# A change to a kernel

A Trainium2 kernel in raw Bass. Each change is traced through the code before it is run; then its result is given, and at the end why.

## The inputs

From the reference program:

~~~python
D_MODEL = 1024
BATCH = 1
SEQ = 512
DEPTH = 1
DEC_BATCH = 1
DEC_SEQ = 64
PAST_LEN = 512
CHUNK = 64
N_META = 16
HEAD_DIM = 64
A_HEADS = 4
B_HEADS = 8
A_WIDTH = A_HEADS * 2 * HEAD_DIM
B_WIDTH = B_HEADS * HEAD_DIM
MIX_WIDTH = A_WIDTH + B_WIDTH
QKV_WIDTH = 3 * MIX_WIDTH
ROT_DIM = HEAD_DIM // 4
ROPE_THETA = 500000.0
Q_BLOCK = 128
N_KEYS = 128
N_EXPERTS = N_KEYS * N_KEYS
PEER_HEADS = 8
PEER_TOPK = 16
D_KEY = 256
TOKEN_BLOCK = 256
EPS = 1e-6
NEG_BIG = -1e30
kernel_name = 'hybrid_diffattn_stickbreak_peer_stream'
_drawn_inputs = setup_inputs
def setup_inputs(seed: int = 0) -> dict:
    key = jax.random.key(seed)
    ks = jax.random.split(key, 19)
    nrm = lambda k, shape, scale=1.0: jax.random.normal(k, shape, jnp.float32) * scale
    t_cache = N_META + PAST_LEN
    return {
        'x_prompt': nrm(ks[0], (BATCH, SEQ, D_MODEL)),
        'x_sample': nrm(ks[1], (DEC_BATCH, DEC_SEQ, D_MODEL)),
        'cache_a_k': nrm(ks[2], (DEPTH, DEC_BATCH, t_cache, A_HEADS, 2 * HEAD_DIM)),
        'cache_a_v': nrm(ks[3], (DEPTH, DEC_BATCH, t_cache, A_HEADS, 2 * HEAD_DIM)),
        'cache_b_k': nrm(ks[4], (DEPTH, DEC_BATCH, t_cache, B_HEADS, HEAD_DIM)),
        'cache_b_v': nrm(ks[5], (DEPTH, DEC_BATCH, t_cache, B_HEADS, HEAD_DIM)),
        'meta_tokens': nrm(ks[6], (N_META, D_MODEL)),
        'g_attn': 1.0 + nrm(ks[7], (DEPTH, D_MODEL), 0.02),
        'w_qkv': nrm(ks[8], (DEPTH, D_MODEL, QKV_WIDTH), D_MODEL ** -0.5),
        'diff_lambda': nrm(ks[9], (DEPTH, 4, HEAD_DIM), 0.1),
        'a_norm_g': 1.0 + nrm(ks[10], (DEPTH, 2 * HEAD_DIM), 0.02),
        'b_norm_g': 1.0 + nrm(ks[11], (DEPTH, HEAD_DIM), 0.02),
        'w_o': nrm(ks[12], (DEPTH, MIX_WIDTH, D_MODEL), MIX_WIDTH ** -0.5),
        'g_ffn': 1.0 + nrm(ks[13], (DEPTH, D_MODEL), 0.02),
        'w_peer_q': nrm(ks[14], (DEPTH, D_MODEL, PEER_HEADS * D_KEY), D_MODEL ** -0.5),
        'peer_sub_keys': nrm(ks[15], (DEPTH, 2, N_KEYS, D_KEY // 2), (D_KEY // 2) ** -0.5),
        'peer_u': nrm(ks[16], (DEPTH, N_EXPERTS, D_MODEL), D_MODEL ** -0.5),
        'peer_v': nrm(ks[17], (DEPTH, N_EXPERTS, D_MODEL), PEER_HEADS ** -0.5),
        'g_final': 1.0 + nrm(ks[18], (D_MODEL,), 0.02),
    }
def setup_inputs(seed=0):
    import zlib
    import numpy as np
    out = dict(_drawn_inputs(seed))
    spreads = {}
    factors = {'diff_lambda': 3.393,
     'a_norm_g': 3.286,
     'b_norm_g': 3.03,
     'g_ffn': 8.462,
     'g_final': 8.307}
    for name, (base, spread) in spreads.items():
        noise = np.random.default_rng([zlib.crc32(name.encode()), seed]).standard_normal(out[name].shape)
        drawn = base * np.exp(spread * noise) if base else spread * noise
        out[name] = __import__('jax').numpy.asarray(drawn.astype(out[name].dtype))
    for name, factor in factors.items():
        out[name] = (out[name] * factor).astype(out[name].dtype)
    return out
~~~

## The kernel

This version passes the check below. Parts that the changes do not touch are left out, as marked.

~~~python
from contextlib import ExitStack
import numpy as np
import concourse.bass as bass
from concourse import mybir
F32 = mybir.dt.float32
F32R = mybir.dt.float32r
U32 = mybir.dt.uint32
ALU = mybir.AluOpType
ACT = mybir.ActivationFunctionType
AX_X = mybir.AxisListType.X
P = 128
D = 1024
KC = D // P
N_META, SEQ, DEC, PAST = 16, 512, 64, 512
HD = 64
AH, BH = 4, 8
KP = N_META + SEQ
T = KP + DEC
TQ = SEQ + DEC
HQ = TQ // 2
HT = T // 2
# ... lines 22 to 24 left out
SCALE = HD ** -0.5
NEG = -1e30
LOWEST = -3.0e38
N_QKV, N_WO, N_PQ = 24, 8, 16
B_WO = N_QKV
B_PQ = B_WO + N_WO
# ... lines 31 to 39 stand in the diff
NG_A, NG_B = 128, 64
HEADS, TOPK = 8, 16
PAIRS = HEADS * TOPK
# ... lines 43 to 89 left out
STORED = N_EXP - KEPT
V_TILES = [*range(N_EXP - KEPT // 2, N_EXP), *range(STORED, N_EXP - KEPT // 2), *range(STORED)]
C_ID, C_TRI, C_ONE, C_SEL, C_TWO, C_MASK, C_NEG, C_IOTA = (P * n for n in range(8))
C_IOTA16 = 8 * P
C_EPS = C_IOTA16 + TOPK
C_W = C_EPS + 1
N_HEADS = AH + BH
# ... lines 97 to 100 left out
Q_FROM = [0, 112, 240, 368, 496]
# ... lines 102 to 112 left out
N_BP = N_BU // 2
B_LAG = 2
PROBS = 4
# ... lines 116 to 121 stand in the diff
A_MAPS = [4, 2, 2, 1]
def a_maps(s):
    return s // 4 * sum(A_MAPS) + sum(A_MAPS[:s % 4])
def mean_tile(c):
    return A_AT + 4 * c + 5
# ... lines 127 to 132 left out
def bass_hybrid_step(nc, x_t, consts, tables, gains, lam_p, cache_k, cache_v, cache_vt, w_tiles, sub_keys,
# ... lines 134 to 137 left out
    with ExitStack() as ctx:
        base = [16512]
        def at(name, shape, dt, off):
            return nc.alloc_sbuf_tensor_at(name, shape, dt, offset=off)
# ... lines 142 to 147 left out
        def sem(name):
            return ctx.enter_context(nc.semaphore(name))
        xh_off = base[0]
# ... lines 151 to 157 left out
        stat = fixed("stat", [P, 16])
# ... lines 159 to 164 left out
        m0_hi = fixed("m0_hi", [P, KC, T], F32R)
        m0_lo = fixed("m0_lo", [P, KC, T], F32R)
        region = base[0]
        assert region <= 229344 - 121472
        off = region
        qkv = at("qkv", [P, 24, T], F32, off)
# ... lines 171 to 177 stand in the diff
        norm_off = off
        off += 4 * 4096
        k_cache = at("k_cache", [P, 8, T], F32, off)
# ... lines 181 to 187 stand in the diff
        nrs = at("nrs", [P, T], F32, norm_off + 2 * T * 4)
        ntmp = at("ntmp", [P, 2, T], F32, norm_off + 4 * T * 4)
        sq_sum = at("sq_sum", [P, T], F32, norm_off + 3 * T * 4)
        n1_off = region + 24 * T * 4
        nsq1 = at("nsq1", [P, 2, T], F32, n1_off)
        sq_sum1 = at("sq_sum1", [P, T], F32, n1_off + 2 * T * 4)
        nrs1 = at("nrs1", [P, 8], F32, n1_off + 3 * T * 4)
        off = m0_off
# ... lines 196 to 199 left out
                off += LOG_BUFS[u] * 2 * U_COLS[u] * 4
        assert off <= region
        wt_a = at("wt_a", [P, 5, P], F32, xh_off)
# ... lines 203 to 208 stand in the diff
        md_lo = at("md_lo", [P, KC, ND], F32R, region + KC * ND * 4)
        ring_off = [region + 2 * KC * ND * 4 + 4096 * k for k in range(3)] + [m0_off + 4096 * k for k in range(4)]
        ring = [at(f"ring{k}", [P, D], F32, ring_off[k]) for k in range(RING_V)]
        raw_u = [raw[:, 0], raw[:, 1]] + [at(f"raw{k}", [P, KC, P], F32, m0_off + 8192 + 4096 * (k - 2))[:] for k in (2, 3)]
        mq_hi = at("mq_hi", [P, KC, TQ], F32R, m0_off)
        mq_lo = at("mq_lo", [P, KC, TQ], F32R, m0_off + KC * TQ * 4)
# ... lines 215 to 230 left out
        off = norm_off + 6 * T * 4
# ... lines 232 to 277 left out
        ss = at("ss", [P, 16], F32, xh_off + 16384)
        ps = ctx.enter_context(nc.psum_tensor("ps", [P, 8, 512], F32))
# ... lines 280 to 282 left out
        ones, sel = cst[:, C_ONE:C_ONE + P], cst[:, C_SEL:C_SEL + N_HEADS * KC]
        two = cst[:, C_TWO:C_TWO + HD]
        negm, iota = cst[:, C_NEG:C_NEG + P], cst[:, C_IOTA:C_IOTA + P]
        iota16, eps = cst[:, C_IOTA16:C_IOTA16 + TOPK], cst[:, C_EPS:C_EPS + 1]
# ... lines 287 to 293 stand in the diff
        half_done = sem("half_done")
        free_qkv, free_wo, free_pq = sem("free_qkv"), sem("free_wo"), sem("free_pq")
        norm_sems = {n: {k: sem(f"{n}_{k}") for k in ("sq", "added", "sum", "std", "rs", "x", "hi", "lo") if k != no}
                     for n, no in (("n1", "x"), ("n2", "rs"))}
# ... lines 298 to 301 left out
        rope_step, rope_done = sem("rope_step"), sem("rope_done")
        lam_in_s = sem("lam_in_s")
        samples_copied = sem("samples_copied")
# ... lines 305 to 311 left out
        ak_stored, bkv_stored = sem("ak_stored"), sem("bkv_stored")
        av_stored = [sem(f"av_stored{h}") for h in range(AH)]
# ... lines 314 to 338 left out
        MULT, ADD, SUB = ALU.mult, ALU.add, ALU.subtract
# ... lines 340 to 369 left out
        def _(sp):
# ... lines 371 to 375 left out
            def load_tile(n):
                sp.wait_ge(w_split, n + 1)
                w = QKV_TILES[n] if n < N_QKV else n
# ... lines 379 to 382 left out
                    load_tile(0)
            def move_out(p):
                w = QKV_TILES[p]
# ... lines 386 to 398 stand in the diff
                    sp.dma_start(kv_out[w // 4 - 2][:, w % 4, :], qkv[:, w, :]).then_inc(bkv_stored, 16)
            for n in range(1, N_QKV + 2):
                load_tile(n)
# ... lines 402 to 498 left out
            for n, (b, m) in enumerate(FIN):
# ... lines 500 to 503 left out
        def _(pool):
            pool.wait_ge(x_in[KC - 1], 16)
            pool.dma_start(lam_in[:], lam_p.partition_broadcast(P)).then_inc(lam_in_s, 16)
            pool.dma_start(tab[:], tables).then_inc(tables_in, 16)
# ... lines 508 to 532 stand in the diff
                    nc.gpsimd.tensor_copy(k_cache[:, 4 + c, KP:T], qkv[:, w, KP:T]).then_inc(samples_copied, 1)
            pool.wait_ge(bkv_stored, 16 * 8)
            pool.wait_ge(ak_stored, 16 * 4)
            pool.wait_ge(half_done, 4 + 2 * B_PQ)
            pool.dma_start(subk[:], sub_keys).then_inc(subk_in, 16)
            pool.wait_ge(norm_sems["n2"]["lo"], KC)
            pool.dma_start(g_bc[:], g_rows[0, :].partition_broadcast(P)).then_inc(bc_in, 16)
            for s, (table, blk, k) in enumerate(OPS):
# ... lines 541 to 553 left out
        def _(pe):
            pe.sem_inc(half_done, 4)
            def tile(n, slot, bank, hi, lo, col, width, ready, chunk=None, beside=None):
                pe.wait_ge(w_split, n + 3)
                for h in range(2):
                    ready(h)
                    c0 = col + h * width
                    m = 0
                    for kc in range(KC):
                        if chunk is not None and h == 0:
                            chunk(kc)
                        for w, x in ((w_hi, hi), (w_hi, lo), (w_lo, hi)):
                            mm = nc.tensor.matmul(ps[:, bank + h, 0:width], w[:, slot, kc, :],
                                                  x[:, kc, c0:c0 + width], start=(m == 0), stop=(m == 23))
                            m += 1
                            if m == 24:
                                mm.then_inc(half_done, 1)
                            if beside is not None:
                                beside(24 * h + m - 1)
            def spread(name, bank, w, r, factor):
                for b in range(5):
                    m = min(P, w - P * b)
                    o = 512 * bank + P * b
                    mm = nc.tensor.matmul(psf[:, o:o + m], factor(b, m), ident[0:m, 0:m], start=True, stop=True)
# ... lines 578 to 588 stand in the diff
                w = (8 if c < 4 else 16) + c
                pe.wait_ge(free_qkv, evicted(w))
                if c or tail:
                    pe.wait_ge(vt_taken, 2 * c + tail)
                if n > A_AT:
                    pe.wait_ge(nm_ln, 2 * len([j for j in range(AH) if mean_tile(j) < n + tail]))
                    pe.wait_ge(a_prob, a_maps(min(NA, n - A_AT)))
                if not tail:
                    for kt in range(4):
                        mm = nc.tensor.transpose(ps[:, 5, kt * P:(kt + 1) * P], qkv[:, w, kt * P:(kt + 1) * P], ident)
                else:
                    pe.wait_ge(caches_in, 48)
                    pe.wait_ge(samples_copied, samples_upto(w))
                    nc.tensor.transpose(ps[0:80, 5, 0:P], qkv[:, w, 512:T], ident)
                    mm = nc.tensor.transpose(ps[0:80, 5, P:2 * P], vs_t[:, c, :], ident)
                mm.then_inc(vt_done, 1)
            def a_scores(s):
                h, kind = s // 4, s % 4
                if s == 0:
# ... lines 608 to 614 stand in the diff
                    pe.wait_ge(nm_ln, 2 * h)
                if kind == 3:
                    pe.wait_ge(caches_in, 48)
                    pe.wait_ge(samples_copied, samples_upto(4 + h))
                for i, o, w in A_SUB[kind]:
                    for b0 in range(0, w, 512):
                        n = min(512, w - b0)
                        for m in range(2):
                            r = slice(HD * m, HD * m + HD)
                            if kind < 3:
                                dst = ps[:, 2 + 2 * m + b0 // 512, o:o + n]
                                q, k = qkv[r, h, N_META + P * i:N_META + P * (i + 1)], qkv[r, 4 + h, b0:b0 + n]
                            else:
                                dst = ps[r, 2 + b0 // 512, 0:n]
# ... lines 629 to 632 left out
            def a_turn(s):
                kind, main = s % 4, A_MAIN[s % 4]
                pe.wait_ge(a_w, s + 1)
                if s:
                    pe.wait_ge(a_wt, s)
                    pe.wait_ge(a_out, s)
                    pe.wait_ge(nm_ln, 2 * len([c for c in range(AH) if mean_tile(c) <= A_AT + s]))
# ... lines 640 to 746 left out
            def b_values(first):
# ... lines 748 to 755 left out
                for g, (kind, kt, o, n) in enumerate(GROUPS[u]):
                    rows = K_ROWS[kt]
                    for idx in pair:
                        h = b_at(idx)[0]
                        r, vc = 64 * (h % 2), 512 + 64 * h
                        if kind == "s":
                            v = vb_cache[:, kt, 64 * h:64 * h + 64] if kt < 4 else v_nat[0:80, 5, vc:vc + 64]
                            dst, start = ps[r:r + 64, 7, 0:64], kt == 0
                        else:
                            v = v_nat[0:rows, kt, vc:vc + 64]
                            dst, start = ps[r:r + 64, 6, Q_FROM[kt]:512], kt == 4
                        mm = nc.tensor.matmul(dst, v, prob[0:rows, idx % PROBS, o:o + n], start=start, stop=True,
                                              skip_group_check=True)
                        if g == len(GROUPS[u]) - 1:
# ... lines 770 to 780 stand in the diff
                        a_scores(n - A_AT)
                    if i in (16, 42) and n in V_COLS:
                        turn_values(n, V_COLS[n], i // 42)
                    if i == 28 and 0 <= n - A_AT - 1 < NA:
                        a_values(n - A_AT - 1)
                    for c in range(AH):
                        if i == 22 and n == mean_tile(c):
                            pe.wait_ge(vt_taken, 2 * len([m for m in V_COLS if m <= n]) - (n in V_COLS))
                            pe.wait_ge(a_wt, min(NA, 4 * c + 5))
                            means(c, 5, 6)
                    if i == 30 and n == N_QKV - 2:
                        pe.wait_ge(b_consts, 1)
                        pe.wait_ge(caches_in, 48)
                        pe.wait_ge(samples_copied, samples_upto(16))
                        pe.wait_ge(free_qkv, evicted(12))
                        pe.wait_ge(a_prob, a_maps(NA))
                        pe.wait_ge(nm_ln, 2 * AH)
                        pe.wait_ge(vt_taken, 16)
# ... lines 799 to 811 stand in the diff
                    if j == 4 * (c - AH) + 9:
                        b_means(c, 0)
                if j < N_BP:
                    if j == 2:
                        pe.wait_ge(free_qkv, 2 * N_QKV)
                        pe.wait_ge(samples_copied, len(SAMPLED))
# ... lines 818 to 820 left out
                for c in range(AH, KC - 1):
                    if j == 4 * (c - AH) + 10:
# ... lines 823 to 859 left out
            for u in range(N_PQ):
                slot = u % 2
                pe.wait_ge(w_split, B_PQ + u + 3)
                for h in range(2):
                    pe.wait_ge(free_pq, 2 * u + h + 1)
                    for kc in range(KC):
                        if u == 0 and h == 0:
                            pe.wait_ge(mq_lo_done, kc + 1)
                        for j, (w, x) in enumerate(((w_hi, mq_hi), (w_hi, mq_lo), (w_lo, mq_hi))):
                            mm = nc.tensor.matmul(ps[:, 2 * slot + h, 0:HQ], w[:, slot, kc, :],
                                                  x[:, kc, h * HQ:(h + 1) * HQ],
# ... lines 871 to 877 stand in the diff
                        pe.wait_ge(rs_kept, 1)
                        for b in range(3):
                            mm = nc.tensor.matmul(ps[:, 7, P * b:P * b + P], rs_keep[:, b:b + 1].broadcast_to((P, P)),
                                                  ident, start=True, stop=True)
                        mm.then_inc(factored["n2"], 1)
# ... lines 883 to 885 left out
            pe.wait_ge(norm_sems["n2"]["lo"], KC)
# ... lines 887 to 959 left out
        def _(act):
# ... lines 961 to 966 left out
            n1 = norm_sems["n1"]
            for c in range(KC):
                act.wait_ge(x_in[c], 16)
                nc.scalar.mul(m0_hi[:, c, :], xh[:, c, :], gn[:, G_ATTN + c:G_ATTN + c + 1]).then_inc(n1["hi"], 1)
                if c == 1:
                    hi_part(0, 0, 1)
            for c in range(KC):
                if c >= 2:
                    act.wait_ge(n1["added"], c - 1)
                nc.scalar.square(nsq1[:, c % 2, :], xh[:, c, :]).then_inc(n1["sq"], 1)
                if c == 3:
# ... lines 978 to 984 stand in the diff
                act.wait_ge(vt_done, 2 * c + tail + 1)
                if not tail:
                    dst, src = v_nat[:, 0:4, P * c:P * c + P], ps[:, 5, 0:512]
                else:
                    dst, src = v_nat[0:80, 4:6, P * c:P * c + P], ps[0:80, 5, 0:2 * P]
                nc.scalar.copy(dst, src.rearrange("p (k c) -> p k c", c=P)).then_inc(vt_taken, 1)
            def a_exps(s):
# ... lines 992 to 994 left out
                if s % 4 == 3:
                    nc.scalar.activation(p_a[:, 0, :], psf[:, 1024:1024 + T], ACT.Exp, bias=stat[:, 0:1],
                                         accum_out=stat[:, 4:5]).then_inc(a_prob, 1)
                    return
                for t, (_, o, w) in enumerate(A_SUB[s % 4]):
                    for m in range(2):
                        k = 2 * t + m
                        nc.scalar.activation(p_a[:, m, o:o + w], ps_maps[:, m, o:o + w], ACT.Exp, bias=stat[:, k:k + 1],
                                             accum_out=stat[:, 4 + k:5 + k]).then_inc(a_prob, 1)
            def a_turned(s):
# ... lines 1005 to 1008 left out
                if kind == 3:
                    nc.scalar.copy(wt_a[:, 0:4, 0:HD], ps[:, 6, 0:4 * HD].rearrange("p (k q) -> p k q", q=HD))
                    nc.scalar.copy(wt_a[0:80, 4, 0:HD], ps[0:80, 6, 4 * HD:5 * HD]).then_inc(a_wt, 1)
# ... lines 1012 to 1016 left out
            def a_given(s):
# ... lines 1018 to 1020 left out
                nc.scalar.copy(qkv[:, 8 + s // 4, q0:q0 + n], ps[:, 7, 256:256 + n]).then_inc(a_out, 1)
            def nm_square(c):
                if c < AH:
                    act.wait_ge(a_out, 4 * c + 4)
                else:
                    act.wait_ge(b_out, c - AH + 1)
                    act.wait_ge(ak_stored, 16 * AH)
                nc.scalar.square(qkv[:, c, 0:TQ], merged(c)).then_inc(nm_sq, 1)
            def nm_log(c, src, o, n):
                nc.scalar.activation(qkv[:, c, o:o + n], src, ACT.Ln, bias=eps,
                                     scale=1.0 / (P if c < AH else HD)).then_inc(nm_ln, 1)
            def nm_logs(c, bank, tail):
                act.wait_ge(nm_sum, c + 1 if c < AH else 2 * c - 3)
                for b, o, n in ((bank, 0, 512), (tail, 512, TQ - 512)):
                    nm_log(c, ps[:, b, 0:n], o, n)
            def nm_half(c, half):
                act.wait_ge(nm_sum, 2 * c - 3 + half)
                nm_log(c, ps[:, 7, HD:HD + HQ], HQ * half, HQ)
            def nm_factor(c):
                act.wait_ge(nm_ln, 2 * c + 2)
                nc.scalar.activation(qkv[:, c, 0:TQ], qkv[:, c, 0:TQ], ACT.Exp, scale=-0.5).then_inc(nm_fac, 1)
            def nm_high(c):
                act.wait_ge(nm_x, c + 1)
                nc.scalar.copy(wo_hi[:, c, 0:TQ], merged(c)).then_inc(nm_hi, 1)
# ... lines 1045 to 1132 left out
                    act.wait_ge(norm_sems["n2"]["added"], c - 1)
                nc.scalar.square(nsq[:, c % 2, 0:TQ], x).then_inc(norm_sems["n2"]["sq"], 1)
# ... lines 1135 to 1148 left out
            for u in range(N_PQ):
                n = B_PQ + u
                hi_part(n + 1, (u + 1) % 2, (n + 1) // 2 + 1)
                for h in range(2):
# ... lines 1153 to 1156 left out
                    if h == 0 and u == 0:
                        act.wait_ge(norm_sems["n2"]["sum"], 1)
                        nc.scalar.activation(nrs[:, 0:5], ps[:, 4, 0:5], ACT.Sqrt, bias=eps,
                                             scale=1.0 / D).then_inc(norm_sems["n2"]["std"], 1)
                        act.wait_ge(rs_kept, 1)
                    if h == 0 and 1 <= u <= KC:
                        c = u - 1
                        act.wait_ge(norm_sems["n2"]["x"], c + 1)
                        nc.scalar.copy(md_hi[:, c], ntmp[:, c % 2, 0:ND]).then_inc(norm_sems["n2"]["hi"], 1)
# ... lines 1166 to 1168 left out
            def take_residual(hb):
# ... lines 1170 to 1172 left out
                dst = h_stage[b][:, o:o + 512] if b < 3 else x_n[:, b - 3, o:o + 512]
                nc.scalar.copy(dst, ps[:, 6 + hb % 2, :]).then_inc(ht_taken, 1)
# ... lines 1175 to 1197 left out
            for i in range(N_EXP):
# ... lines 1199 to 1224 left out
                dst = act_st[:, i % 4] if i < STORED else acts(V_TILES.index(i))
                nc.scalar.activation(dst, ps[:, i % 2, 0:ND], ACT.Gelu).then_inc(act_done, 1)
# ... lines 1227 to 1265 left out
        def _(dve):
            TT, TS = nc.vector.tensor_tensor, nc.vector.tensor_scalar
            def lo_part(n, slot, src=None):
                dve.wait_ge(hi_ready, n + 1)
                TT(w_lo[:, slot], raw[:, slot] if src is None else src, w_hi[:, slot].bitcast(F32), SUB).then_inc(w_split, 1)
            def add_squares(name, c, squares, total, w):
                n = norm_sems[name]
# ... lines 1273 to 1275 left out
                TT(total[:, 0:w], squares[:, 0, 0:w] if c == 1 else total[:, 0:w], squares[:, c % 2, 0:w],
                   ADD).then_inc(n["added"], 1)
            def lambdas():
                dve.wait_ge(lam_in_s, 16)
                lp = lam_in[:].rearrange("p (a b d) -> p a b d", a=2, b=2)
                TT(lp[:, :, 0, :], lp[:, :, 0, :], lp[:, :, 1, :], MULT).then_inc(lam_step, 1)
                dve.wait_ge(lam_step, 1)
                nc.vector.tensor_reduce(lam[:, 0:2], lp[:, :, 0, :], AX_X, ADD).then_inc(lam_step, 1)
                dve.wait_ge(lam_exp, 1)
                TT(lam[:, 4:5], lam[:, 3:4], lam[:, 2:3], SUB).then_inc(lam_step, 1)
                dve.wait_ge(lam_step, 3)
                TS(lam[:, 5:6], lam[:, 4:5], -LAM_INIT, None, ADD).then_inc(lam_step, 1)
                TS(gn[:, G_A:G_A + 1], gn[:, G_A:G_A + 1], 1.0 - LAM_INIT, None, MULT).then_inc(lam_step, 1)
                dve.wait_ge(lam_step, 5)
                nc.vector.memset(lam[0:HD, 6:7], 1.0)
                nc.vector.tensor_copy(lam[HD:P, 6:7], lam[HD:P, 5:6]).then_inc(lam_step, 1)
                dve.wait_ge(lam_step, 6)
            dve.wait_ge(consts_in, 32)
            n1 = norm_sems["n1"]
            for c in range(KC):
                dve.wait_ge(n1["hi"], c + 1)
                nc.vector.scalar_tensor_tensor(m0_lo[:, c, :], xh[:, c, :], gn[:, G_ATTN + c:G_ATTN + c + 1],
                                               m0_hi[:, c, :].bitcast(F32), MULT, SUB).then_inc(n1["lo"], 1)
                if c == 1:
                    lo_part(0, 0)
            for c in range(1, KC):
                add_squares("n1", c, nsq1, sq_sum1, T)
                if c == 3:
                    lo_part(1, 1)
# ... lines 1305 to 1310 stand in the diff
            k_step = 0
            def a_step_done(ins):
                nonlocal k_step
# ... lines 1314 to 1316 left out
            def a_greatest(s):
                dve.wait_ge(a_s, 2 * s + 2)
                if s % 4 == 3:
                    nc.vector.tensor_reduce(stat[:, 0:1], psf[:, 1024:1024 + T], AX_X, ALU.max, negate=True).then_inc(a_neg, 1)
# ... lines 1321 to 1332 left out
            def a_combine(s):
# ... lines 1334 to 1337 left out
                if kind == 3:
                    TS(w_two[:], two, stat[:, 8:9], lam[:, 6:7], MULT, MULT).then_inc(a_w, 1)
# ... lines 1340 to 1344 left out
                for t, (_, o, w) in enumerate(subs):
                    last = nc.vector.scalar_tensor_tensor(p_a[:, 0, o:o + w], p_a[:, 1, o:o + w], stat[:, 12 + t:13 + t],
                                                          p_a[:, 0, o:o + w], MULT, ADD)
                last.then_inc(a_w, 1)
            def nm_scaled(c):
                dve.wait_ge(nm_fac, c + 1)
                nc.vector.scalar_tensor_tensor(merged(c), merged(c), gn[:, G_A:G_A + 1] if c < AH else gn[:, G_B:G_B + 1],
                                               qkv[:, c, 0:TQ], MULT, MULT).then_inc(nm_x, 1)
            def nm_low(c):
                dve.wait_ge(nm_hi, c + 1)
# ... lines 1355 to 1369 stand in the diff
                take_half(u, 0)
                if 0 <= s < NA:
                    a_combine(s)
                for c in range(AH):
                    if u == mean_tile(c) + 1:
# ... lines 1375 to 1380 stand in the diff
            def softplus(idx):
                dve.wait_ge(b_ln, idx + 1)
                for rows, o, n in UNITS[b_at(idx)[1]]:
                    t = t_abs[idx % 4][0:rows, o:o + n]
                    last = nc.vector.scalar_tensor_tensor(t, ps[0:rows, bank_of(idx), o:o + n], 0.0, t, ALU.max, ADD)
# ... lines 1386 to 1405 left out
            def b_taken(c):
                dve.wait_ge(b_av, 8 * c + 8)
                if c >= 1:
                    dve.wait_ge(nm_ln, 2 * (AH + c))
# ... lines 1410 to 1412 left out
                nc.vector.tensor_copy(qkv[:, 20 + c, KP:T], ps[:, 7, 0:64]).then_inc(b_out, 1)
# ... lines 1414 to 1429 left out
            def route_low(c):
                dve.wait_ge(mq_hi_done, c + 1)
                nc.vector.scalar_tensor_tensor(mq_lo[:, c], xh[:, c, N_META:T], gn[:, G_FFN + c:G_FFN + c + 1],
                                               mq_hi[:, c].bitcast(F32), MULT, SUB).then_inc(mq_lo_done, 1)
            for u in range(N_WO):
                lo_part(B_WO + u + 1, (u + 1) % 2)
                for h in range(2):
                    dve.wait_ge(half_done, 2 * (B_WO + u) + h + 5)
                    dst = xh[:, u, N_META + h * HQ:N_META + (h + 1) * HQ]
                    dve.wait_ge(x_in[u], 32)
                    TT(dst, ps[:, 2 * (u % 2) + h, 0:HQ], dst, ADD).then_inc(free_wo, 1)
# ... lines 1441 to 1468 left out
            n2 = norm_sems["n2"]
            def dense_low(c):
                dve.wait_ge(n2["hi"], c + 1)
                TT(md_lo[:, c], ntmp[:, c % 2, 0:ND], md_hi[:, c].bitcast(F32), SUB).then_inc(n2["lo"], 1)
            for u in range(N_PQ):
                lo_part(B_PQ + u + 1, (u + 1) % 2)
                if u == 0:
                    dve.wait_ge(n2["std"], 1)
                    nc.vector.reciprocal(rs_keep[:, 0:5], nrs[:, 0:5]).then_inc(rs_kept, 1)
                if 1 <= u <= KC:
                    c = u - 1
                    dve.wait_ge(factored["n2"], 1)
                    if c >= 2:
                        dve.wait_ge(n2["lo"], c - 1)
                    nc.vector.scalar_tensor_tensor(ntmp[:, c % 2, 0:ND], xh[:, c, N_META:N_META + ND],
                                                   gn[:, G_FFN + c:G_FFN + c + 1], ps[:, 7, 0:ND],
                                                   MULT, MULT).then_inc(n2["x"], 1)
# ... lines 1486 to 1578 left out
            def gates_of(s):
# ... lines 1580 to 1586 left out
                if s in (RT_A, RT_B):
                    nc.vector.scalar_tensor_tensor(idx_b[:] if s == RT_B else idx_a[:], routed[:, s, 0, 0:n], float(P),
                                                   routed[:, s, 1, 0:n], MULT, ADD).then_inc(idx_ready, 1)
# ... lines 1590 to 1598 left out
            def gathered(s):
# ... lines 1600 to 1604 left out
                if s == N_U:
                    dve.wait_ge(gl_done, 2)
                    TT(actg[:, 0], actg[:, 0], routed[:, RT_A, 2, :], MULT)
                    TT(actg[:, 1, 0:PAIRS // 2], actg[:, 1, 0:PAIRS // 2],
                       routed[:, RT_B, 2, 0:PAIRS // 2], MULT).then_inc(gl_gated, 1)
# ... lines 1610 to 1615 left out
                dst, by = acc[:, blk, k % 2], actg[:, blk, k:k + 1]
                if s == N_U:
                    dve.wait_ge(v_done, KEPT // 2)
                if k < 2:
                    TS(dst, rows, by, None, MULT).then_inc(gath_used, 1)
                else:
                    dve.wait_ge(gath_used, s - 1)
                    nc.vector.scalar_tensor_tensor(dst, rows, by, dst, MULT, ADD).then_inc(gath_used, 1)
            def normed_rows():
# ... lines 1625 to 1627 left out
                for blk in range(2):
                    nc.vector.scalar_tensor_tensor(x_n[:, blk], x_n[:, blk], rs_keep[:, 3 + blk:4 + blk],
                                                   g_bc[:], MULT, MULT).then_inc(xn_ready, 1)
# ... lines 1631 to 1648 left out
            def product(i):
# ... lines 1650 to 1657 left out
                TT(p, p, g_in[grp % 2][:, :, V_TILES[i] % GL_TILES, :], MULT).then_inc(p_made, 1)
            def p_low(i):
                if i in SPLIT:
# ... lines 1661 to 1664 left out
                    TT(p_lo[:, q % 3], acts(i), p_hi[:, q % 3].bitcast(F32), SUB).then_inc(p_ready, 1)
            def v_low(i):
                if i in SPLIT:
# ... lines 1668 to 1671 left out
                    TT(v_lo[q % 2], v_buf[i % V_SLOTS][:], v_hi[q % 2].bitcast(F32), SUB).then_inc(v_ready, 1)
# ... lines 1673 to 1678 left out
            for i in range(N_EXP):
# ... lines 1680 to 1685 left out
                for s in v_ops(i):
                    gathered(s)
                    if s == N_VB - 1:
                        dve.wait_ge(gath_used, N_VB)
                        TT(acc[:, 1, 0], acc[:, 1, 0], acc[:, 1, 1], ADD).then_inc(b_sum, 1)
                    if s == B_FOLD_OP:
                        dve.wait_ge(b_folded, 16)
                        dve.wait_ge(b_sum, 1)
                        TT(acc[0:64, 1, 0], acc[0:64, 1, 0], b_half[0:64], ADD).then_inc(b_sum, 1)
# ... lines 1695 to 1703 left out
            TT(h_fin[0:64, 4], h_fin[0:64, 4], acc[0:64, 1, 0], ADD).then_inc(y_sum, 1)
            dve.wait_ge(gath_used, N_OPS)
            fin(TT(acc[:, 0, 0], acc[:, 0, 0], acc[:, 0, 1], ADD))
            TT(h_fin[:, 3], h_fin[:, 3], acc[:, 0, 0], ADD).then_inc(y_sum, 1)
# ... lines 1708 to 1713 left out
            for n, (b, m) in enumerate(FIN):
# ... lines 1715 to 1717 left out
                nc.vector.scalar_tensor_tensor(h_fin[0:m, b], h_fin[0:m, b], ss[0:m, 8 + n:9 + n], g_bc[0:m],
                                               MULT, MULT).then_inc(y_ready, 1)
def constants():
# ... lines 1721 to 1725 left out
    for j in range(KC):
        for d in range(P):
            head = j if j < 4 else 4 + 2 * (j - 4) + d // HD
            c[d, C_SEL + N_HEADS * j + head] = 1.0 / (P if j < 4 else HD)
    half = HD // 8
    d = np.arange(P)
    c[:, C_TWO:C_TWO + HD] = k % HD == np.arange(HD)[None, :]
    c[:, C_MASK:C_MASK + P] = k < m
    c[:, C_NEG:C_NEG + P] = np.where(k < m, 0, NEG)
    c[:, C_IOTA:C_IOTA + P] = m
    c[:, C_IOTA16:C_IOTA16 + TOPK] = np.arange(TOPK)
# ... lines 1737 to 1748 stand in the diff
    import concourse.bacc as bacc
    from concourse.bass_utils import run_bass_kernel_spmd
    consts, tab = constants()
    x = np.concatenate([meta_tokens, x_prompt[0], x_sample[0]], axis=0)
    x_t = x.T.reshape(KC, P, T).transpose(1, 0, 2)
    col = lambda g: np.asarray(g).reshape(-1, P).T
    gains = np.concatenate([col(g_attn[0]), col(g_ffn[0]), col(g_final), col(a_norm_g[0]),
                            np.concatenate([b_norm_g[0], b_norm_g[0]]).reshape(P, 1)], axis=1)
    def k_t(c):
        return np.asarray(c).reshape(KP, 4, P).transpose(2, 1, 0)
    cache_k = np.concatenate([k_t(cache_a_k[0, 0]), k_t(cache_b_k[0, 0])], axis=1)
# ... lines 1760 to 1789 left out
~~~

## The check

Each version is built for the chip and then run in the instruction-level simulator with its race detector on. The run must end, and the outputs must be finite and agree with the reference within bounds. A version can fail by a data race, a semaphore race, a deadlock, NaN or inf, wrong values, a read of memory that it has not written, or a refusal by the build. The simulator fills memory that was never written with NaN and refuses most reads of bytes that still belong to an earlier tile.

## Change 1, to the kernel above

~~~diff
--- before.py
+++ after.py
@@ -31,9 +31,8 @@
 B_U = B_PQ + N_PQ
 N_EXP = 128
 QKV_TILES = [0, 4, 8, 1, 5, 9, 2, 6, 10, 3, 7, 11, 20, 21, 22, 23, 16, 12, 17, 13, 18, 14, 19, 15]
-ROPED = [w for w in QKV_TILES if w < 8]
 SAMPLED = [w for w in QKV_TILES if w // 4 in (1, 2, 4, 5)]
-V_COLS = {3: 0, 7: 1, 11: 2, 15: 3, 16: 4, 17: 5, 19: 6, 20: 7}
+V_COLS = {4: 0, 7: 1, 11: 2, 15: 3, 16: 4, 17: 5, 19: 6, 20: 7}
 def evicted(w):
     return 2 * QKV_TILES.index(w) + 2
 ND = 384
@@ -116,6 +115,7 @@
 def b_at(idx):
     return 2 * (idx // 8) + idx % 2, idx % 8 // 2
 A_AT = 4
+FIRST_BANK = [0, 2, 4, 0]
 NA = 4 * AH
 A_SUB = [[(0, 0, 144), (1, 144, 272)], [(2, 0, 400)], [(3, 0, 528)], [(4, 0, T)]]
 A_MAIN = [3, 3, 4, 4]
@@ -171,7 +171,7 @@
         off += 24 * T * 4
         v_nat = at("v_nat", [P, 6, 1024], F32, off)
         off += 6 * 4096
-        rtmp = at("rtmp", [P, T], F32, off)
+        r_own = at("r_own", [HD, T], F32, off)
         vs_t = at("vs_t", [P, 8, 80], F32, off + T * 4)
         factor1 = at("factor1", [P, T], F32, off + T * 4 + 2560)
         vb_cache = at("vb_cache", [P, 4, 512], F32, off + 8192)
@@ -181,7 +181,7 @@
         wo_hi = at("wo_hi", [P, KC, T], F32R, region)
         wo_lo = at("wo_lo", [P, KC, T], F32R, off)
         off += 8 * T * 4
-        tab = at("tab", [P, 2, T], F32, off)
+        tab = at("tab", [HD, 2, T], F32, off)
         off += 2 * T * 4
         assert off <= 229344
         nsq = at("nsq", [P, 2, T], F32, norm_off)
@@ -203,6 +203,7 @@
         va_cache = at("va_cache", [P, 4, 512], F32, xh_off + 2560)
         p_a = at("p_a", [P, 2, T], F32, xh_off + 10752)
         w_two = at("w_two", [P, HD], F32, xh_off + 10752 + 2 * T * 4)
+        r_rot = at("r_rot", [HD, T], F32, xh_off + 10752 + 2 * T * 4 + 256)
         t_abs = [at(f"t_abs{k}", [P, 512], F32, xh_off + 2048 * k) for k in range(4)]
         prob = at("prob", [P, PROBS, 512], F32, xh_off + 10752)
         md_hi = at("md_hi", [P, KC, ND], F32R, region)
@@ -287,7 +288,7 @@
         consts_in, x_in = sem("consts_in"), [sem(f"x_in{c}") for c in range(KC)]
         factored = {n: sem(f"{n}_factored") for n in ("n1", "n2")}
         tables_in, caches_in, va_cache_in = sem("tables_in"), sem("caches_in"), sem("va_cache_in")
-        rtmp_clear, rot_in = sem("rtmp_clear"), sem("rot_in")
+        rot_in, rot_back = sem("rot_in"), sem("rot_back")
         raw_in = [sem(f"raw_in{k}") for k in range(RAW_SLOTS)]
         hi_ready = sem("hi_ready")
         w_split = sem("w_split")
@@ -386,13 +387,23 @@
                 if w // 4 == 3:
                     return
                 sp.wait_ge(free_qkv, evicted(w))
+                if w < 4:
+                    return
                 if w < 8:
-                    sp.wait_ge(rtmp_clear, 1)
-                    if ROPED.index(w):
-                        sp.wait_ge(rope_done, ROPED.index(w))
-                    for r in (0, HD):
-                        sp.dma_start(rtmp[r:r + 8, :], qkv[r + 8:r + 16, w, :]).then_inc(rot_in, 16)
-                        sp.dma_start(rtmp[r + 8:r + 16, :], qkv[r:r + 8, w, :]).then_inc(rot_in, 16)
+                    h = w - 4
+                    if h:
+                        sp.wait_ge(rot_back, 64 * h)
+                    for t, c in enumerate((h, 4 + h)):
+                        for m in range(2):
+                            o, r = 32 * t + 16 * m, HD * m
+                            sp.dma_start(r_own[o:o + 16, :], qkv[r:r + 16, c, :]).then_inc(rot_in, 16)
+                            sp.dma_start(r_rot[o:o + 8, :], qkv[r + 8:r + 16, c, :]).then_inc(rot_in, 16)
+                            sp.dma_start(r_rot[o + 8:o + 16, :], qkv[r:r + 8, c, :]).then_inc(rot_in, 16)
+                    sp.wait_ge(rope_done, h + 1)
+                    for t, c in enumerate((h, 4 + h)):
+                        for m in range(2):
+                            o, r = 32 * t + 16 * m, HD * m
+                            sp.dma_start(qkv[r:r + 16, c, :], r_own[o:o + 16, :]).then_inc(rot_back, 16)
                 elif w < 12:
                     sp.dma_start(kv_out[1][:, w - 8, :], qkv[:, w, :]).then_inc(av_stored[w - 8], 16)
                 else:
@@ -508,25 +519,16 @@
             pool.dma_start(k_cache[:, :, 0:KP], cache_k).then_inc(caches_in, 16)
             pool.dma_start(vs_t[:, :, 0:N_META], cache_vt).then_inc(caches_in, 16)
             pool.dma_start(vb_cache[:], cache_v[:, :, 512:1024]).then_inc(caches_in, 16)
-            nc.gpsimd.memset(rtmp[:], 0.0).then_inc(rtmp_clear, 1)
             pool.wait_ge(norm_sems["n1"]["sq"], KC)
             pool.wait_ge(norm_sems["n1"]["lo"], KC)
             pool.dma_start(va_cache[:], cache_v[:, :, 0:512]).then_inc(va_cache_in, 16)
-            pool.wait_ge(tables_in, 16)
             for w in QKV_TILES:
                 c = w % 4
                 pool.wait_ge(free_qkv, evicted(w))
-                if w < 8:
-                    k = ROPED.index(w)
-                    pool.wait_ge(rot_in, 64 * k + 64)
-                    nc.gpsimd.tensor_tensor(qkv[:, w, :], qkv[:, w, :], tab[:, 0, :], MULT).then_inc(rope_step, 1)
-                    nc.gpsimd.tensor_tensor(rtmp[:], rtmp[:], tab[:, 1, :], MULT).then_inc(rope_step, 1)
-                    pool.wait_ge(rope_step, 2 * k + 2)
-                    nc.gpsimd.tensor_tensor(qkv[:, w, :], qkv[:, w, :], rtmp[:], ADD).then_inc(rope_done, 1)
-                    if w >= 4:
-                        pool.wait_ge(rope_done, k + 1)
-                        nc.gpsimd.tensor_copy(k_cache[:, c, KP:T], qkv[:, w, KP:T]).then_inc(samples_copied, 1)
-                        pool.dma_start(kv_out[0][:, c, :], qkv[:, w, :]).then_inc(ak_stored, 16)
+                if w // 4 == 1:
+                    pool.wait_ge(rot_back, 64 * c + 64)
+                    nc.gpsimd.tensor_copy(k_cache[:, c, KP:T], qkv[:, w, KP:T]).then_inc(samples_copied, 1)
+                    pool.dma_start(kv_out[0][:, c, :], qkv[:, w, :]).then_inc(ak_stored, 16)
                 elif w // 4 in (2, 5):
                     nc.gpsimd.tensor_copy(vs_t[:, c + w // 20 * 4, N_META:80], qkv[:, w, KP:T]).then_inc(samples_copied, 1)
                 elif w // 4 == 4:
@@ -578,11 +580,11 @@
                 mm.then_inc(factored[name], 1)
             def split_of(name):
                 return lambda kc: pe.wait_ge(norm_sems[name]["lo"], kc + 1)
-            def stat(name, squares, w):
+            def stat(name, squares, w, bank):
                 pe.wait_ge(norm_sems[name]["added"], KC - 1)
                 for b in range(5):
                     m = min(P, w - P * b)
-                    mm = nc.tensor.matmul(ps[0:m, 4, b:b + 1], squares[:, P * b:P * b + m], ones[:, 0:1],
+                    mm = nc.tensor.matmul(ps[0:m, bank, b:b + 1], squares[:, P * b:P * b + m], ones[:, 0:1],
                                           start=(b == 0), stop=True, skip_group_check=True)
                 return mm
             def turn_values(n, c, tail):
@@ -608,7 +610,7 @@
                     pe.wait_ge(free_qkv, 8)
                 else:
                     pe.wait_ge(a_prob, a_maps(s))
-                pe.wait_ge(rope_done, 2 * h + 2)
+                pe.wait_ge(rot_back, 64 * h + 64)
                 if kind == 2:
                     pe.wait_ge(vt_taken, 2 * len([n for n in V_COLS if n < A_AT + s]))
                 if kind == 2 and h >= 1:
@@ -770,11 +772,14 @@
                             mm.then_inc(b_av, 1)
             def projection(n):
                 def ready(h):
-                    if n >= 2:
-                        pe.wait_ge(free_qkv, 2 * (n - (2 if n < 5 else 1)) + h + 1)
+                    if n >= 3:
+                        pe.wait_ge(free_qkv, h + 1 if n == 3 else 2 * n + h - 1)
                 def beside(i):
                     if n == 1 and i == 23:
-                        stat("n1", sq_sum1, T).then_inc(norm_sems["n1"]["sum"], 1)
+                        stat("n1", sq_sum1, T, 7).then_inc(norm_sems["n1"]["sum"], 1)
+                    if n == 2 and i == 23:
+                        pe.wait_ge(norm_sems["n1"]["rs"], 2)
+                        spread("n1", 6, T, 1, lambda b, m: nrs1[0:m, b:b + 1].broadcast_to((m, P)))
                     if i == 3 and 0 <= n - A_AT - 1 < NA:
                         a_turn(n - A_AT - 1)
                     if i == 10 and 0 <= n - A_AT < NA:
@@ -799,13 +804,10 @@
                         b_logits(0)
                     if i == 20 and n == N_QKV - 1:
                         b_logits(2)
-                tile(n, n % 2, 2 * (n % 2) if n < A_AT else 0, m0_hi, m0_lo, 0, HT, ready,
+                tile(n, n % 2, FIRST_BANK[n] if n < A_AT else 0, m0_hi, m0_lo, 0, HT, ready,
                      chunk=split_of("n1") if n == 0 else None, beside=beside)
             pe.wait_ge(consts_in, 32)
             for n in range(N_QKV):
-                if n == 2:
-                    pe.wait_ge(norm_sems["n1"]["rs"], 2)
-                    spread("n1", 6, T, 1, lambda b, m: nrs1[0:m, b:b + 1].broadcast_to((m, P)))
                 projection(n)
             for j in range(2, N_BP + B_LAG + 1):
                 for c in range(AH, KC - 1):
@@ -871,7 +873,7 @@
                                                   start=(kc == 0 and j == 0), stop=(kc == KC - 1 and j == 2))
                     mm.then_inc(half_done, 1)
                     if h == 0 and u == 0:
-                        stat("n2", sq_sum, TQ)
+                        stat("n2", sq_sum, TQ, 4)
                         nc.tensor.matmul(ps[64:P, 4, 4:5], sq_sum[:, 4 * P:TQ], ones[:, 0:1], start=False, stop=True,
                                          skip_group_check=True).then_inc(norm_sems["n2"]["sum"], 1)
                     if h == 0 and u == 1:
@@ -978,7 +980,7 @@
                     hi_part(1, 1, 1)
             act.wait_ge(n1["sum"], 1)
             for m, o, n in ((P, 0, 4), (T - 4 * P, 4, 1)):
-                nc.scalar.activation(nrs1[0:m, o:o + n], ps[0:m, 4, o:o + n], ACT.Sqrt, bias=eps[0:m],
+                nc.scalar.activation(nrs1[0:m, o:o + n], ps[0:m, 7, o:o + n], ACT.Sqrt, bias=eps[0:m],
                                      scale=1.0 / D).then_inc(n1["std"], 1)
             nc.scalar.preload_act_table_set("natural_log_exp_and_others")
             def take_values(c, tail):
@@ -1305,6 +1307,7 @@
             dve.wait_ge(n1["std"], 2)
             for m, o, n in ((P, 0, 4), (T - 4 * P, 4, 1)):
                 nc.vector.reciprocal(nrs1[0:m, o:o + n], nrs1[0:m, o:o + n]).then_inc(n1["rs"], 1)
+            lo_part(2, 0)
             dve.wait_ge(factored["n1"], 1)
             nc.vector.tensor_copy(factor1[:], psf[:, 512 * 6:512 * 6 + T]).then_inc(factor1_ready, 1)
             dve.wait_ge(factor1_ready, 1)
@@ -1355,15 +1358,23 @@
                 TT(wo_lo[:, c, 0:TQ], merged(c), wo_hi[:, c, 0:TQ].bitcast(F32), SUB).then_inc(nm_lo, 1)
             def take_half(u, h):
                 dve.wait_ge(half_done, 2 * u + h + 5)
-                dst, src = qkv[:, QKV_TILES[u], h * HT:(h + 1) * HT], ps[:, (2 * (u % 2) if u < A_AT else 0) + h, 0:HT]
+                dst, src = qkv[:, QKV_TILES[u], h * HT:(h + 1) * HT], ps[:, (FIRST_BANK[u] if u < A_AT else 0) + h, 0:HT]
                 f = factor1[:, h * HT:(h + 1) * HT]
                 if QKV_TILES[u] // 4 in (0, 3):
                     nc.vector.scalar_tensor_tensor(dst, src, SCALE, f, MULT, MULT).then_inc(free_qkv, 1)
                 else:
                     TT(dst, src, f, MULT).then_inc(free_qkv, 1)
+            def rope(h):
+                dve.wait_ge(rot_in, 192 * h + 192)
+                TT(r_own[:], r_own[:], tab[:, 0, :], MULT).then_inc(rope_step, 1)
+                TT(r_rot[:], r_rot[:], tab[:, 1, :], MULT).then_inc(rope_step, 1)
+                dve.wait_ge(rope_step, 2 * h + 2)
+                TT(r_own[:], r_own[:], r_rot[:], ADD).then_inc(rope_done, 1)
             for u in range(N_QKV):
                 s = u - A_AT
-                if u >= 1:
+                if u == 1:
+                    lo_part(3, 1)
+                elif u >= 3:
                     lo_part(u + 1, (u + 1) % 2)
                 if 0 <= s < NA:
                     a_greatest(s)
@@ -1375,6 +1386,10 @@
                         nm_scaled(c)
                     if u == mean_tile(c) + 2:
                         nm_low(c)
+                if u % 3 == 2 and u < 3 * AH:
+                    if u == 2:
+                        dve.wait_ge(tables_in, 16)
+                    rope(u // 3)
                 take_half(u, 1)
                 if u == 2:
                     lambdas()
@@ -1737,12 +1752,11 @@
     c[:, C_EPS] = EPS
     inv = (np.float32(500000.0) ** (-np.arange(half, dtype=np.float32) * np.float32(2.0) / np.float32(2 * half)))
     ang = np.arange(T, dtype=np.float32)[None, :] * inv.astype(np.float32)[:, None]
-    tab = np.zeros((P, 2, T), np.float32)
-    tab[:, 0] = 1
-    for j in range(P):
-        if d[j] % HD < 2 * half:
-            tab[j, 0] = np.cos(ang[d[j] % half])
-            tab[j, 1] = np.sin(ang[d[j] % half]) * (-1 if d[j] % HD < half else 1)
+    tab = np.zeros((HD, 2, T), np.float32)
+    for j in range(HD):
+        r = j % (2 * half)
+        tab[j, 0] = np.cos(ang[r % half])
+        tab[j, 1] = np.sin(ang[r % half]) * (-1 if r < half else 1)
     return c, tab
 def kernel(x_prompt, x_sample, cache_a_k, cache_a_v, cache_b_k, cache_b_v, meta_tokens, g_attn, w_qkv,
            diff_lambda, a_norm_g, b_norm_g, w_o, g_ffn, w_peer_q, peer_sub_keys, peer_u, peer_v, g_final):
~~~

### Trace

1. Hunks in order.
- `ROPED` is dropped; V_COLS key 3 becomes 4.
- `FIRST_BANK = [0, 2, 4, 0]` is added.
- `rtmp` becomes `r_own` [64, T] at the same offset; `tab` shrinks to 64 partitions; `r_rot` [64, T] is placed over `xh`.
- Semaphore `rtmp_clear` becomes `rot_back`.
- SP's `move_out` gathers rotary rows of tiles h and 4+h, waits, and returns them.
- Pool loses memset, rotary arithmetic and the `tables_in` wait.
- `stat` takes a bank (n1: 7, n2: 4). PE scores wait on `rot_back`.
- `ready` gets new counts; the n1 `spread` moves inside tile 2.
- ACT's Sqrt reads bank 7.
- DVE runs `lo_part(2)` and `lo_part(3)` earlier, uses `FIRST_BANK`, and gains `rope(h)`.
- The host table is rebuilt with 64 rows.

2. Projection banks. Tile 0 uses banks 0,1; tile 1 uses 2,3; tile 2 uses 4,5; tile 3 and later use 0,1. `ready` skips n<3, whose banks are fresh. At n=3 it waits free_qkv 1 then 2, which are take_half(0,0) and (0,1). At n=4 it waits 2*4+h-1 = 7, 8, the two halves of tile 3. At n=23 it waits 45, 46, the halves of tile 22. `take_half` reads the same `FIRST_BANK[u]`. These agree.

3. Can bank 7 of the statistic collide with the spread? `stat` writes bank 7, columns 0..4, after tile 1's first half. ACT reads them under `sum` and raises `std`; DVE waits `std` 2 and raises `rs`; PE waits `rs` 2 before `spread`, whose b=4 piece lands at 512*6+512, bank 7 columns 0..79. ACT's read therefore precedes it. DVE copies banks 6 and 7 after `factored`, while PE's other half of tile 2 is in bank 5. The spread follows the 24th matmul, so bank 4's group is already complete. No conflict.

4. Does moving `spread` into tile 2 make a cycle? Tile 2 needs `w_split`, from `lo_part(2)`. DVE now runs `lo_part(2, 0)` before `dve.wait_ge(factored["n1"], 1)`, so PE gets its weights and reaches i=23. `lo_part(3,1)` follows at u=1 and `lo_part(4,0)` at u=3, so none is skipped or repeated. `lo_part(2)` now precedes take_half(0), so reuse of `w_lo` slot 0 rests on `hi_ready` 3. The body of `hi_part` is left out. ACT must itself not overwrite `w_hi` slot 0 before tile 0 ends, and `pe.sem_inc(half_done, 4)` fits such a wait, but the line is not printed.

5. Bank 5 for value transposes. V_COLS 4 gives `turn_values(4, 0, ·)` at i=16 and 42. It waits `evicted(8)` = 6, so tile 2 has left banks 4,5. a_scores(0), at i=10, waits free_qkv 8 and writes banks 2 and 4 (widths 144+272). Kind 2 at n=6 reaches bank 5 and waits `vt_taken` 2*1. a_values(0) comes at n=5, after the turn. The ACT loop that calls `take_values` is left out.

6. Rotary counts. Per h there are 2*2*3 = 12 gathers, 192 counts; `rope` waits 192, 384, 576, 768. There are 4 returns, 64 counts; readers wait 64h+64. Can DMAs of h+1 satisfy a wait for h? The next gathers follow `sp.wait_ge(rope_done, h + 1)` and `sp.wait_ge(rot_back, 64 * h)`, so each group is complete before the next begins. The Trainium skill's DMA page warns about two transfers in flight sharing a semaphore; here only full group totals are awaited. `rope_step` reaches 2h+2 from DVE alone.

7. Can SP's blocking wait on `rope_done` deadlock? w=4,5,6,7 sit at p=1,4,7,10; the ropes are at u=2,5,8,11. For p=1 SP waits free_qkv 4, finished at u=1. The loop bound `N_QKV + 2` suggests that move_out lags load_tile by at least two tiles, though the call is unprinted. Then load_tile(3) precedes p=1, load_tile(6) precedes p=4, load_tile(12) precedes p=10. DVE needs `lo_part(6)` at u=5 and `lo_part(12)` at u=11, both already loaded. `load_tile(12)` needs `lo_part(10)`, at u=9. At u=5, take_half(5,0) needs tile 5's first half, whose scores need only `rot_back` 64, from u=2. Head 1 scores at n=8 need 128, from u=5; head 3 at n=16 needs 256, from u=11. There is no cycle.

8. Pool's samples. Pool now stalls on `rot_back` before copying K. The tail turn at n=7 needs w=4,8,5 copied, so `rot_back` 128 from u=5. At n=15 it needs w=7, from u=11. Both are earlier. Pool stores K to `kv_out[0]` after the same wait, so it sees the rotated rows.

9. Space for `r_rot`. It spans xh_off+15744 to 18112: `w_two` ends at 10752+4736+256 = 15744, and `xh` ends at 18944. Are the `xh` readers finished? The first gather waits free_qkv 4; take_half follows DVE's own lo reads, which waited for ACT's `hi`, and follows the `std` chain, which closes ACT's squares. `prob` overlaps it but is written only after the B logits, beyond `evicted(12)`, while the last rope is at u=11. `ss` is late. `r_own` keeps `rtmp`'s bytes, and the n1 scratch (about 7.1 KiB) lies inside `v_nat`.

10. Rotary values. Rows o..o+15 of `r_own` come from r..r+15; `r_rot` takes r+8..r+15 then r..r+7. With half = 8 the table gives cos of r%8 and sin negative for r<8: x1 cos − x2 sin, x2 cos + x1 sin, as the old table did. All 64 rows are written by 4 groups of 16, so the removed memset is not missed. The operands start at partition 0 in SBUF, legal for VectorE, and none starts in another quadrant. The two products are separated from the sum by `rope_step`, the semaphore that the Trainium skill's VectorE page demands for a read after a write on one engine. `tables_in` 16 is awaited at u=2. The DRAM declaration of `tables` is left out.

11. Does anything touch the rotary rows between gather and return? The query tile h is at index 3h, evicted before index 3h+1. Pool and PE wait `rot_back`. `nm_square` overwrites tile h only after `a_out` 4h+4, behind those scores. No unordered access remains in the printed lines.

12. Forecast: no fault follows from the printed code. The riskiest new access is the return DMA into `qkv` read by the scores, closed by `pe.wait_ge(rot_back, 64 * h + 64)`. Residual doubt lies in the unprinted ACT loop and `hi_part`. A pass is expected.

Verdict before the run: it passes the check (chance of passing: 86 in 100).

### Result

The version passed the check. It also gave the right result on a Trainium2 chip.

## Why change 1 passed

A near version deadlocked:

~~~text
DeadlockException: Deadlock detected!
simulate(): machine quiescent with 41 timeline(s) still parked — deadlock:
  core 0 I-12887: parked on SemWait { wait: SyncWait { sync_type: semaphore, id: 116, ant_name: Some("raw_in0"), wait_mode: sem_ge_imm, wait_value: Some(48), wait_reg: None }, receive_overhead_ns: 4 }
  core 0 I-1358: parked on SemWait { wait: SyncWait { sync_type: semaphore, id: 123, ant_name: Some("free_qkv"), wait_mode: sem_ge_imm, wait_value: Some(2), wait_reg: None }, receive_overhead_ns: 8 }
[cut]
~~~

From that version to this one:

~~~diff
--- before.py
+++ after.py
@@ -1308,4 +1308,5 @@
             for m, o, n in ((P, 0, 4), (T - 4 * P, 4, 1)):
                 nc.vector.reciprocal(nrs1[0:m, o:o + n], nrs1[0:m, o:o + n]).then_inc(n1["rs"], 1)
+            lo_part(2, 0)
             dve.wait_ge(factored["n1"], 1)
             nc.vector.tensor_copy(factor1[:], psf[:, 512 * 6:512 * 6 + T]).then_inc(factor1_ready, 1)
@@ -1372,5 +1373,7 @@
             for u in range(N_QKV):
                 s = u - A_AT
-                if u >= 1:
+                if u == 1:
+                    lo_part(3, 1)
+                elif u >= 3:
                     lo_part(u + 1, (u + 1) % 2)
                 if 0 <= s < NA:
~~~

The likeliest place to break is the move of `spread("n1", 6, T, 1, ...)` from before `projection(2)` into tile 2 at `n == 2 and i == 23`. `factored["n1"]` now rises only after PE has begun tile 2, and `tile` first waits `pe.wait_ge(w_split, n + 3)`, 5 for n = 2. Read with the other slot waits, that count fits two starting credits (their line is not printed) plus `lo_part(0)`, `lo_part(1)` and `lo_part(2)`.

`lo_part(2, 0)` stands ahead of `dve.wait_ge(factored["n1"], 1)`, so PE gets the weights and reaches the spread. `u == 1` then does `lo_part(3, 1)`, and `u >= 3` resumes at `lo_part(4, 0)`: each tile is split once.

In the near version `lo_part(2)` came only at u = 1, behind that DVE wait. PE waited for DVE and DVE for PE. The message fits: `free_qkv` 2 is `evicted(0)`, which no half of tile 0 ever supplied. `raw_in0` 48 is likely ACT awaiting the third load of slot 0, tile 4, which SP never issued: it stands either at `sp.wait_ge(w_split, n + 1)` or, earlier, at the `free_qkv` wait of `move_out(0)`, whose call is not printed. The printed part of the message shows neither PE nor DVE; that pair comes from the code. The rule, that a wait must not precede the work its own increment needs, comes from the code.

The trace in hindsight. The forecast was right. Step 4 decided it: "DVE now runs `lo_part(2, 0)` before `dve.wait_ge(factored["n1"], 1)`, so PE gets its weights" is the order whose absence deadlocked the near version.

One number is false: step 9's "about 7.1 KiB" is 7,136 bytes, about 7.0 KiB, which still lies inside `v_nat`. Step 4 is too narrow where it says that reuse of `w_lo` slot 0 "rests on `hi_ready` 3": printed lines order it too, since `lo_part(2, 0)` follows DVE's wait on `std` 2, and `std` follows `sum`, which PE raises after tile 0. Step 8 is incomplete: "needs w=4,8,5 copied" omits w = 9, since `turn_values` with c = 1 reads `vs_t[:, 1, :]`; `rot_back` 128 stays right. It also skips the tail turn at n = 4, which needs w = 4 and 8, so `rot_back` 64 from u = 2.

Steps 4, 5, 7 and 10 rested on left-out lines: `hi_part`, the ACT loop, the `move_out` call and the declaration of `tables`. The pass settles those doubts for the simulator; the chip run adds a right result there.

To carry over. When a producer moves from before a matmul tile to inside it, list what that tile waits for at its start, and check that no engine supplying it first waits for the moved producer's signal.
